# A change to a kernel

A Trainium2 kernel in raw Bass. Each change is traced through the code before it is run; then its result is given, and at the end why.

## The inputs

From the reference program:

~~~python
D_MODEL = 1024
BATCH = 1
SEQ = 512
DEPTH = 2
NORM_EPS = 1e-6
ROPE_BASE = 10000.0
RW_HEADS = 4
RW_HEAD_DIM = 64
RW_DIM = RW_HEADS * RW_HEAD_DIM
RW_DECAY_RANK = 32
RW_A_RANK = 32
RW_V_RANK = 32
RW_GATE_RANK = 64
RW_GN_EPS = 64e-5
RW_IN = 3 * RW_DIM + RW_DECAY_RANK + RW_A_RANK + RW_GATE_RANK
RET_HEADS = 4
RET_HEAD_DIM = 64
RET_DIM = RET_HEADS * RET_HEAD_DIM
RET_CHUNK = 128
RET_IN = 4 * RET_DIM
MLA_HEADS = 8
MLA_NOPE = 64
MLA_ROPE = 32
MLA_V = 64
MLA_Q_RANK = 384
MLA_KV_RANK = 256
MLA_DIM = MLA_HEADS * MLA_V
MLA_IN = MLA_Q_RANK + MLA_KV_RANK + MLA_ROPE
ATTN_BLOCK = 128
IN_DIM = RW_IN + RET_IN + MLA_IN
MIX_DIM = RW_DIM + RET_DIM + MLA_DIM
D_FF = -(-(8 * D_MODEL) // (3 * 256)) * 256
N_EVEN = (DEPTH + 1) // 2
N_ODD = DEPTH // 2
RG_WIDTH = D_MODEL
RG_HEADS = 8
RG_HEAD_DIM = RG_WIDTH // RG_HEADS
RG_CONV = 4
RG_C = 8.0
RG_CONV_LEFT = 2
SC_WIDTH = D_MODEL
SC_CONV = 3
SC_CONV_LEFT = 1
EVEN_IN = 2 * RG_WIDTH + 4 * SC_WIDTH
GLA_HEADS = 4
def setup_inputs(seed=0):
    out = dict(first_inputs(seed))
    for name, value in second_inputs(seed + 1).items():
        if name != "x":
            out[name + "_2"] = value
    return out
def setup_inputs(seed=0):
    import zlib
    import numpy as np
    out = dict(_drawn_inputs(seed))
    spreads = {}
    factors = {'rw_gn_b': 3.125,
     'rw_v0': 28.192,
     'mla_q_norm': 3.71,
     'rg_gate_b_2': 8.0,
     'rw_v1': 6.404,
     'rw_v2': 6.641}
    for name, (base, spread) in spreads.items():
        noise = np.random.default_rng([zlib.crc32(name.encode()), seed]).standard_normal(out[name].shape)
        drawn = base * np.exp(spread * noise) if base else spread * noise
        out[name] = jnp.asarray(drawn.astype(out[name].dtype))
    for name, factor in factors.items():
        out[name] = (out[name] * factor).astype(out[name].dtype)
    return out
~~~

## The kernel

This version passes the check below. Parts that the changes do not touch are left out, as marked.

~~~python
from contextlib import ExitStack
import numpy as np
import concourse.bass as bass
from concourse import mybir
ALU = mybir.AluOpType
ACT = mybir.ActivationFunctionType
F32 = mybir.dt.float32
F32R = mybir.dt.float32r
I32 = mybir.dt.int32
AX_X = mybir.AxisListType.X
P = 128
D = 1024
T = 512
NT = T // P
DT = D // P
DEPTH = 2
EPS = 1e-6
# ... lines 18 to 22 left out
RW_CHUNK = 64
NC = T // RW_CHUNK
HALF_E = float(np.exp(-0.5))
RET_H = 4
MLA_H, MLA_NOPE, MLA_ROPE, MLA_V = 8, 64, 32, 64
MLA_QK = MLA_NOPE + MLA_ROPE
QT, KVT = 3, 2
Q_RANK, KV_RANK = QT * P, KVT * P
# ... lines 31 to 34 left out
GLA_H, GLA_DV = 4, 256
GLA_CHUNK = 64
BANKS = 8
SLOTS = 2
SLOT = 2048
NEG = -3.0e38
# ... lines 41 to 47 stand in the diff
for _l in range(DEPTH):
    for _name, _n in (("attn_norm", DT), ("mu", RW_PA), ("w0", 2), ("a0", 2), ("k_k", 2), ("k_a", 2),
                      ("r_k", 2), ("gn_w", 2), ("gn_b", 2), ("v0", 2), ("q_norm", QT), ("kv_norm", KVT),
                      ("ffn_norm", DT)):
# ... lines 52 to 58 stand in the diff
CON = {}
def _con(name, n):
    CON[name] = (sum(c for _, c in CON.values()), n)
_con("ident", P)
# ... lines 63 to 71 stand in the diff
for _b in LEVELS:
    _con(f"lower_off{_b}", RW_CHUNK)
_con("ident_heads", RW_HD)
_con("rot_mla", P)
_con("decay", RET_H * T)
_con("carry", T)
NCON = sum(c for _, c in CON.values())
def constants():
    c = np.zeros((P, NCON), np.float32)
    def put(name, a):
        o, n = CON[name]
        c[:, o:o + n] = a
    i = np.arange(P)
    row, col = i[:, None], i[None, :]
    same = row // RW_CHUNK == col // RW_CHUNK
# ... lines 87 to 95 left out
    put("rot_ret", rot)
    rot = np.zeros((P, P))
    for m in range(P):
        if m % MLA_ROPE < 16:
            rot[m + 16, m] = -1.0
        else:
# ... lines 102 to 110 stand in the diff
    put("own_lower_pair", (at // 2 == to // 2) & (at > to))
    for b in LEVELS:
        put(f"lower_off{b}", (at // (2 * b) == to // (2 * b)) & (at // b > to // b))
    put("causal", np.where(np.arange(T)[None, :] <= row + T - P, 0.0, -NEG))
    inv = np.stack([
        np.float32(10000.0) ** (-(np.float32(2) * (i % 32).astype(np.float32)) / np.float32(64)),
# ... lines 117 to 141 left out
        for half in range(2):
# ... lines 143 to 162 left out
        for half in range(2):
            plan.append((f"odd_out{n}_{half}", 4 * T))
    return plan
def pack_slabs(x):
# ... lines 167 to 174 left out
        return np.concatenate([cols(w, s, P) for s in starts], axis=1)
    out = {}
    for l in range(DEPTH):
# ... lines 178 to 195 left out
        kv = x["mla_w_kv_up"][l].reshape(KV_RANK, MLA_H, MLA_NOPE + MLA_V)
# ... lines 197 to 208 left out
    for m in range(DT):
        xa, za, xb, gb, gc, zb = (n * D + m * P for n in range(6))
# ... lines 211 to 215 left out
    for n in range(4):
# ... lines 217 to 219 left out
        rows = x["odd_w_out_2"][0][n % 2 * 4 * P:(n % 2 + 1) * 4 * P]
        out[f"odd_out{n // 2}_{n % 2}"] = cols(rows, n // 2 * T, T)
    out["odd_lr"] = padded(w, 3072, 32, 0)
    return np.concatenate([out[name].ravel() for name, _ in slab_plan()])
def pack_gates(x):
    return np.ascontiguousarray(x["rg_gate_w_2"][0].reshape(4, DT, P, P).transpose(2, 1, 0, 3).reshape(P, DT, 4 * P))
def pack_params(x):
    a = np.zeros((P, NPAR), np.float32)
    def put(name, v):
        o, n = PAR[name]
        a[:, o:o + n] = v.reshape(n, P).T
# ... lines 231 to 240 left out
    put("even_post", x["even_norm_post_2"][0])
    put("conv_w", x["rg_conv_w_2"][0])
    put("conv_b", x["rg_conv_b_2"][0])
    put("gate_b", x["rg_gate_b_2"][0])
    put("lam", x["rg_lambda_2"][0])
# ... lines 246 to 252 stand in the diff
NSMALL = GLR + 2 * T
GATE_BIAS = 32
def pack_small(x):
    a = np.zeros((P, NSMALL), np.float32)
# ... lines 257 to 270 left out
        self.sem, self.value = None, 0
    def up(self, sem):
        self.given[id(sem)] = self.given.get(id(sem), 0) + 1
        self.sem, self.value = sem, self.given[id(sem)]
        return sem
    def next(self, sem, n=1):
        self.seen[id(sem)] = self.seen.get(id(sem), 0) + n
        return self.seen[id(sem)]
def two_blocks(nc, x_in, pos_in, slabs_in, par_in, small_in, gates_in, con_in, gain_in, out):
    with ExitStack() as ctx:
        def sb(name, shape, dt=F32):
            return ctx.enter_context(nc.sbuf_tensor(name, shape, dt))
        def sem(name):
            return ctx.enter_context(nc.semaphore(name))
# ... lines 285 to 289 left out
        ring_low = sb("ring_low", [P, SLOTS, SLOT], F32R)
        ring_high_plain = nc.alloc_sbuf_tensor_at("ring_high_plain", [P, SLOTS, SLOT], F32, offset=high_at)
        ring_low_plain = nc.alloc_sbuf_tensor_at("ring_low_plain", [P, SLOTS, SLOT], F32, offset=low_at)
# ... lines 293 to 303 left out
        stat = sb("stat", [P, 4, MLA_H * NT])
        rstd = sb("rstd", [P, T])
        rstd_token = sb("rstd_token", [P, NT])
        out_squares = sb("out_squares", [P, NT, 2])
        out_rstd = sb("out_rstd", [P, 3, NT])
        both_gains = sb("both_gains", [P, DT])
# ... lines 310 to 315 stand in the diff
        def R(t):
            return arena_split[:, t, :]
        def flat(t, n):
            return arena[:, t:t + n, :].rearrange("p a b -> p (a b)")
        def cst(name):
            o, n = CON[name]
            return con[:, o:o + n]
        def pr(name, m=0):
            o, _ = PAR[name]
            return par[:, o + m:o + m + 1]
# ... lines 326 to 331 left out
        slab_high_ready, slab_split = sem("slab_high_ready"), sem("slab_split")
        high_ready, parts_ready = sem("high_ready"), sem("parts_ready")
        slab_loaded = [sem(f"slab_loaded{i}") for i in range(SLOTS)]
        psum_ready, act_released, dve_released = sem("psum_ready"), sem("act_released"), sem("dve_released")
        act_done, dve_done, pool_done = sem("act_done"), sem("dve_done"), sem("pool_done")
# ... lines 337 to 389 left out
        ebuf_used = sem("ebuf_used")
        lam_exp_ready = sem("lam_exp_ready")
# ... lines 392 to 397 stand in the diff
        gla_o_used = sem("gla_o_used")
        stored = sem("stored")
        plan = slab_plan()
        slab_index = {name: n for n, (name, _) in enumerate(plan)}
        split_slabs = [name for name, _ in plan]
        split_index = {name: n for n, name in enumerate(split_slabs)}
# ... lines 404 to 418 left out
            return A((30, 47)[d])[:, 0, :]
        def ring_tile(side, n):
# ... lines 421 to 435 stand in the diff
            if j < 2:
                return trig[:, 2 * j + n, :]
# ... lines 438 to 450 left out
        def finished(key):
            return book[key][0] + 1
        def bank(key):
            return banks[book[key][0] % BANKS]
        def taken(key):
            _, who, count = book[key]
            return released[who], count
        block = ctx.enter_context(nc.Block())
        @block.tensor
        def _(pe):
            cnt = Count()
            def group(key, owner):
                n = len(order)
                if n >= BANKS:
                    _, who, count = book[order[n - BANKS]]
                    pe.wait_ge(released[who], count)
                owned[owner].append(key)
                book[key] = (n, owner, len(owned[owner]))
                order.append(key)
                return banks[n % BANKS]
# ... lines 471 to 486 left out
            def parts(highs, lows):
# ... lines 488 to 492 left out
            def gemm(key, owner, out_rows, weights, rights, step=None, N=T):
                b = group(key, owner)
                for k, (w, r) in enumerate(zip(weights, rights)):
                    if step:
                        step(k)
                    mm = pe.matmul(b[out_rows, 0:N], w, r, start=(k == 0), stop=(k == len(weights) - 1))
                mm.then_inc(psum_ready, 1)
# ... lines 500 to 502 left out
            rows = slice(0, P)
# ... lines 504 to 802 left out
            for l in range(DEPTH):
# ... lines 804 to 847 left out
                for half in range(2):
                    for j in range(half * FH, (half + 1) * FH):
                        if j == 0:
                            both = split_slab(f"gu{l}_0")
                            split_gemm(("up", l, 0), "dve", split_tiles(both, DT * P, DT), fn_parts, parts_step)
# ... lines 853 to 907 left out
            def gla_gates(hd):
# ... lines 909 to 911 left out
                for d in range(2):
                    b = group(("gz", hd, d), "dve")
                    o = GLR + d * T + hd * P
                    for j in range(NT):
                        js = slice(j * P, (j + 1) * P)
                        mm = pe.matmul(b[:, js], A(24)[0:GATE_BIAS + 1, 0, js], small[0:GATE_BIAS + 1, o:o + P],
                                       start=(j == 0), stop=(j == NT - 1))
                    mm.then_inc(psum_ready, 1)
# ... lines 920 to 931 stand in the diff
                    b = group(("gv", n, jj), "act")
                    for i in range(2):
# ... lines 934 to 938 left out
                if n == 0:
# ... lines 940 to 995 stand in the diff
                    b = group(("ht", j, n), "act")
# ... lines 997 to 1020 stand in the diff
            for n in range(2):
                w = []
                for half in range(2):
                    w += [[side[:, k * T:(k + 1) * T] for side in split_slab(f"odd_out{n}_{half}")] for k in range(4)]
                held = [group(("oo", j, n), "dve") for j in range(NT)]
                together = DT - 2 if n == 0 else 4
                for k in range(together):
                    if n == 0:
# ... lines 1029 to 1034 stand in the diff
                            parts_step(k)
                        mm = product(bk[:, :], token_mix(k, j), w[k], False, k == DT - 1)
# ... lines 1037 to 1040 left out
        def _(act):
            cnt = Count()
            f = act.activation
            def copy_out(key, dst, rows=slice(0, P), n=T, scale=1.0, func=ACT.Copy):
                act.wait_ge(psum_ready, finished(key))
                b = bank(key)
                f(dst, b[rows, 0:n], func, scale=scale).then_inc(cnt.up(act_released), 1)
            def inverse_root(key, to, n, eps=0):
                act.wait_ge(psum_ready, finished(key))
                b = bank(key)
                f(to, b[:, :], ACT.Ln, bias=epsilon[:, eps:eps + 1], scale=1.0 / n).then_inc(cnt.up(act_done), 1)
                act.wait_ge(cnt.sem, cnt.value)
                f(to, to, ACT.Exp, scale=-0.5).then_inc(cnt.up(act_released), 1)
            def inverse_length(key, to):
                act.wait_ge(psum_ready, finished(key))
                b = bank(key)
                f(to, b[:, :], ACT.Relu, bias=epsilon[:, 4:5]).then_inc(cnt.up(act_done), 1)
                act.wait_ge(cnt.sem, cnt.value)
                f(to, to, ACT.Ln, bias=epsilon[:, 2:3]).then_inc(cnt.up(act_done), 1)
                act.wait_ge(cnt.sem, cnt.value)
                f(to, to, ACT.Exp, scale=-0.5).then_inc(cnt.up(act_released), 1)
            splits = []
            def prepare(name, slabs=SLOTS):
                for n in range(len(splits), min(split_index[name] + slabs, len(split_slabs))):
                    slab, cols = plan[slab_index[split_slabs[n]]]
                    at = slab_index[slab]
                    act.wait_ge(slab_loaded[at % SLOTS], 16 * (at // SLOTS + 1))
                    if n >= SLOTS:
                        act.wait_ge(psum_ready, slab_group[slab_index[split_slabs[n - SLOTS]]] + 1)
                    f(ring_high[:, n % SLOTS, 0:cols], ring[:, at % SLOTS, 0:cols],
                      ACT.Copy).then_inc(cnt.up(slab_high_ready), 1)
                    splits.append(slab)
            def high(dst, src):
                f(R(dst), src, ACT.Copy).then_inc(cnt.up(high_ready), 1)
# ... lines 1075 to 1349 left out
            def outputs(name, tag, slab_of, base):
                for m in range(DT):
# ... lines 1352 to 1356 left out
                    f(A(49 + m % 2)[:, 0, :], A(base + m)[:, 0, :], ACT.Square).then_inc(cnt.up(square_ready), 1)
# ... lines 1358 to 1362 left out
            for m in range(DT):
                act.wait_ge(residual_ready, cnt.next(residual_ready))
                f(R(HN_HIGHS[m]), h[:, m, :], ACT.Copy, scale=pr("odd_pre", m)).then_inc(cnt.up(high_ready), 1)
                f(A(m)[:, 0, :], h[:, m, :], ACT.Square).then_inc(cnt.up(residual_square_ready), 1)
            inverse_root(("ss", "odd"), rstd[:, :], D)
            for m in range(4):
# ... lines 1369 to 1376 stand in the diff
                    f(z, bank(("gz", hd, d))[:, :], ACT.Abs).then_inc(cnt.up(act_done), 1)
                    act.wait_ge(cnt.sem, cnt.value)
                    f(z, z, ACT.Exp, scale=-1.0).then_inc(cnt.up(act_done), 1)
# ... lines 1380 to 1393 stand in the diff
                    gla_exps(n - 1)
                if n < 2:
                    gla_logs(n)
                if n == 0:
                    act.wait_ge(rstd_column_ready, cnt.next(rstd_column_ready))
                for jj in range(2):
                    act.wait_ge(psum_ready, finished(("gv", n, jj)))
                    b = bank(("gv", n, jj))
                    dst = A(8 + 4 * jj, 4).rearrange("p (i a) d -> p i (a d)", i=2)
                    for i in range(2):
                        ins = f(dst[:, i, n * 256:(n + 1) * 256], b[:, i * 256:(i + 1) * 256], ACT.Copy,
                                scale=rstd_token[:, 2 * jj + i:2 * jj + i + 1])
                        ins.then_inc(cnt.up(act_released if i else act_done), 1)
# ... lines 1407 to 1410 left out
            act.preload_act_table_set(ROOTS)
            def gla_kt(hd):
# ... lines 1413 to 1427 stand in the diff
                    high(16 + m, A(gla_mix(m))[:, 0, :])
            def tokens(j):
                for n in range(2):
                    copy_out(("ht", j, n), token_h(j, n))
            gla_kt(0)
            gla_logs(2)
# ... lines 1434 to 1442 stand in the diff
            tokens(2)
            gla_out(1)
            gla_kt(3)
            gla_inverse_root(1)
# ... lines 1447 to 1457 stand in the diff
                for j in range(NT):
                    act.wait_ge(psum_ready, finished(("oo", j, n)))
                    f(A(49)[:, 0, :], bank(("oo", j, n))[:, :], ACT.Square,
                      accum_out=out_squares[:, j, n:n + 1]).then_inc(cnt.up(out_square_ready), 1)
                    act.wait_ge(cnt.sem, cnt.value)
                    if n == 0:
                        f(out_rstd[:, 0, j:j + 1], out_squares[:, j, 0:1], ACT.Identity, bias=epsilon[:, 0:1],
                          scale=1.0 / D).then_inc(cnt.up(act_done), 1)
# ... lines 1466 to 1469 left out
                    else:
                        f(out_rstd[:, 1, j:j + 1], out_squares[:, j, 1:2], ACT.Ln, bias=out_rstd[:, 0, j:j + 1],
                          scale=1.0 / D).then_inc(cnt.up(act_done), 1)
                        act.wait_ge(cnt.sem, cnt.value)
                        f(out_rstd[:, 2, j:j + 1], out_rstd[:, 1, j:j + 1], ACT.Exp, scale=-0.5).then_inc(cnt.up(out_rstd_ready), 1)
        @block.vector
        def _(dve):
            cnt = Count()
            tt, stt, ts, cp = dve.tensor_tensor, dve.scalar_tensor_tensor, dve.tensor_scalar, dve.tensor_copy
            MUL, ADD, SUB, MAX, MIN = ALU.mult, ALU.add, ALU.subtract, ALU.max, ALU.min
            def sum_squares(before=None):
                acc = A(51)[:, 0, :]
                for m in range(DT):
# ... lines 1483 to 1490 left out
                    else:
                        cp(acc, sq).then_inc(cnt.up(sig), 1)
            def scaled(key, dst, rows=slice(0, P)):
                dve.wait_ge(psum_ready, finished(key))
                tt(dst, bank(key)[rows, :], rstd[rows, :], MUL).then_inc(cnt.up(dve_released), 1)
# ... lines 1496 to 1506 left out
            def prepare(name, slabs=SLOTS):
                for n in range(len(splits), min(split_index[name] + slabs, len(split_slabs))):
                    slab, cols = plan[slab_index[split_slabs[n]]]
                    at = slab_index[slab] % SLOTS
                    dve.wait_ge(slab_high_ready, cnt.next(slab_high_ready))
                    tt(ring_low[:, n % SLOTS, 0:cols], ring[:, at, 0:cols], ring_high[:, n % SLOTS, 0:cols].bitcast(F32),
                       SUB).then_inc(cnt.up(slab_split), 1)
                    splits.append(slab)
# ... lines 1515 to 1973 left out
            for m in range(DT):
# ... lines 1975 to 1991 left out
                last = m == DT - 1
# ... lines 1993 to 2008 left out
            def post_norm(tag, gain, signal, slab_of, base, pre=None):
# ... lines 2010 to 2012 left out
                dve.wait_ge(*taken(("ss", tag)))
                gained = []
                for m in range(DT + 2):
                    if m < DT:
                        y = A(base + m)[:, 0, :]
                        stt(y, y, pr(gain, m), A(52)[:, 0, :], MUL, MUL).then_inc(cnt.up(dve_done), 1)
# ... lines 2019 to 2025 left out
            dve.wait_ge(*taken(("ss", "odd")))
            cp(stat[:, 0, 0:1], stat[:, 1, 0:1]).then_inc(cnt.up(rstd_token_ready), 1)
            for m in range(8):
                dve.wait_ge(psum_ready, finished(("qk", m)))
                stt(A(m)[:, 0, :], bank(("qk", m))[:, :], P ** -0.5 if m < 4 else 1.0, rstd[:, :], MUL,
                    MUL).then_inc(cnt.up(dve_released), 1)
# ... lines 2032 to 2034 left out
            scaled("lr", A(24)[0:32, 0, :], slice(0, 32))
            norm_columns("odd")
            def gla_log_gates(hd):
                for d in range(2):
                    dve.wait_ge(gla_log_ready, cnt.next(gla_log_ready))
# ... lines 2040 to 2104 stand in the diff
            for n in range(4):
                prepare(f"odd_v{n}")
                if 1 <= n <= 2:
                    gla_decayed(n - 1)
                if n < 2:
                    gla_log_gates(n)
            for m in range(8):
# ... lines 2112 to 2131 stand in the diff
            def out_tile(j, n):
                return A(OUT_TILE + 2 * j + n)[:, 0, :]
            dve.wait_ge(gain_loaded, 16)
            for n in range(2):
                for j in range(NT):
                    dve.wait_ge(out_square_ready, cnt.next(out_square_ready))
                    tt(out_tile(j, n), bank(("oo", j, n))[:, :], A(OUT_GAIN + n)[:, 0, :], MUL).then_inc(cnt.up(dve_released), 1)
# ... lines 2139 to 2143 left out
                    else:
                        dve.wait_ge(cnt.sem, cnt.value)
                        dve.wait_ge(out_rstd_ready, cnt.next(out_rstd_ready))
                        for half in range(2):
                            y = out_tile(j, half)
                            stt(y, y, out_rstd[:, 2, j:j + 1], token_h(j, half), MUL, ADD).then_inc(cnt.up(output_ready), 1)
        @block.gpsimd
        def _(pool):
# ... lines 2152 to 2164 left out
            for l in range(DEPTH):
# ... lines 2166 to 2168 left out
                pool.tensor_copy(A(31, 8)[64:96], src.broadcast_to((32, 8, T))).then_inc(cnt.up(krope_spread), 1)
                pool.wait_ge(cnt.sem, cnt.value)
                v, first, gate = A(14, 2), A(8, 2), A(0, 2)
                pool.wait_ge(shifted_ready, cnt.next(shifted_ready))
                if l:
                    pool.tensor_tensor(first, first, v, ALU.subtract).then_inc(cnt.up(pool_done), 1)
# ... lines 2175 to 2188 left out
                end = decay_end[:, :, :].rearrange("p a c -> p (a c)")[:, :, None].broadcast_to((P, 2 * NC, RW_CHUNK))
# ... lines 2190 to 2272 left out
~~~

## The check

Each version is built for the chip and then run in the instruction-level simulator with its race detector on. The run must end, and the outputs must be finite and agree with the reference within bounds. A version can fail by a data race, a semaphore race, a deadlock, NaN or inf, wrong values, a read of memory that it has not written, or a refusal by the build. The simulator fills memory that was never written with NaN and refuses most reads of bytes that still belong to an earlier tile. The race detector takes semaphore waits and drains, with what follows from them, as order. Queue order serves between TensorE's matmuls and transposes, except in the row-tile case below; on another engine it does not order a compute instruction's write after an earlier compute instruction's read, whatever the distance. It also counts as data races, when nothing orders them, two engines on one PSUM bank and 32-partition quadrant, reads included; two matmuls from different row tiles of one tiling mode into one bank and quadrant; and two Pool instructions in which different Q7 cores both read or both write the same 16 partitions, the cores being counted from each operand's start partition. A wait on an engine's compute instruction covers its earlier compute instructions. Most reads of SBUF or PSUM bytes last written under another tensor's name are refused, padding included.

## Change 1, to the kernel above

~~~diff
--- before.py
+++ after.py
@@ -41,7 +41,6 @@
 TINY = 1e-24
 ROOTS = "natural_log_exp_and_others"
 LEVELS = (2, 4, 8, 16, 32)
-GLA_PARTS = ((0, 2), (1, 3), (5,), (4, 6))
 PAR = {}
 def _par(name, n):
     PAR[name] = (sum(c for _, c in PAR.values()), n)
@@ -52,7 +51,7 @@
         _par(f"{_name}{_l}", _n)
 _par("final_norm", DT)
 for _name, _n in (("even_pre", DT), ("even_post", DT), ("conv_w", 4 * DT), ("conv_b", DT), ("gate_b", 4 * DT),
-                  ("lam", 2 * DT), ("sc_w", 3 * DT), ("odd_pre", DT), ("odd_post", DT), ("b_gate", 2 * GLA_H),
+                  ("lam", 2 * DT), ("sc_w", 3 * DT), ("odd_pre", DT), ("odd_post", DT),
                   ("gla_norm", 2)):
     _par(_name, _n)
 NPAR = sum(c for _, c in PAR.values())
@@ -63,9 +62,10 @@
 _con("ones", P)
 _con("inv_freq", 2)
 FIRST_CON = 2 * P + 2
-for _name in ("ones64", "rot_ret", "upper", "lower",
-              ):
+for _name in ("ones64", "rot_ret", "gla_long"):
     _con(_name, P)
+for _name in ("gla_short", "sum_forward", "sum_backward"):
+    _con(_name, GLA_CHUNK)
 _con("causal", T)
 for _name in ("own_upper", "own_upper_strict", "own_upper_pair", "own_lower_pair"):
     _con(_name, RW_CHUNK)
@@ -102,9 +102,13 @@
             rot[m - 16, m] = 1.0
     put("rot_mla", rot)
     put("ident_heads", np.eye(P)[:, :RW_HD] + np.eye(P)[:, RW_HD:])
-    put("upper", same & (row <= col))
-    put("lower", same & (row >= col))
     at, to = (i % RW_CHUNK)[:, None], np.arange(RW_CHUNK)[None, :]
+    early = row < GLA_CHUNK
+    put("gla_long", np.where(early, row <= col, row >= col))
+    put("gla_short", np.where(early, at >= to, at <= to))
+    last, first = to == GLA_CHUNK - 1, to == 0
+    put("sum_forward", np.where(early, np.where(last, 1.0, -1.0 * (at > to)), at <= to))
+    put("sum_backward", np.where(early, at >= to, np.where(first, 1.0, -1.0 * (at < to))))
     put("own_upper", at <= to)
     put("own_upper_strict", at < to)
     put("own_upper_pair", (at // 2 == to // 2) & (at < to))
@@ -246,7 +250,6 @@
     put("sc_w", x["sc_conv_w_2"][0])
     put("odd_pre", x["odd_norm_pre_2"][0])
     put("odd_post", x["odd_norm_post_2"][0])
-    put("b_gate", x["gla_b_gate_2"][0])
     put("gla_norm", x["gla_norm_g_2"][0])
     return a
 LORA, V1, V2, GLR = 0, 2 * RW_DIM, 2 * RW_DIM + 64, 2 * RW_DIM + 64 + RW_DIM
@@ -310,6 +313,7 @@
         epsilon = sb("epsilon", [P, 5])
         decay_end = sb("decay_end", [P, 2, NC])
         gla_dec = sb("gla_dec", [P, 3, 2, NC])
+        gla_through = sb("gla_through", [P, 3, 2, NT])
         banks = [ctx.enter_context(nc.psum_tensor(f"bank{i}", [P, T], F32)) for i in range(BANKS)]
         def A(t, n=1):
             return arena[:, t:t + n, :]
@@ -392,6 +396,9 @@
         lam_ready = sem("lam_ready")
         gla_log_ready = sem("gla_log_ready")
         gate_ones_ready = sem("gate_ones_ready")
+        gla_exps_ready = sem("gla_exps_ready")
+        gla_reads_ready = sem("gla_reads_ready")
+        gla_states_ready = sem("gla_states_ready")
         gla_inputs_ready = sem("gla_inputs_ready")
         gla_pt_ready = sem("gla_pt_ready")
         gla_mix_ready = sem("gla_mix_ready")
@@ -421,15 +428,39 @@
             return side[:, n // 4, n % 4 * T:(n % 4 + 1) * T]
         def gla_t(hd, d, i):
             n = 3 * d + i
-            return ring_tile(ring_high_plain, n) if hd % 3 == 2 else A((25, 47)[hd % 3] + n)[:, 0, :]
+            if hd < 2:
+                return A((25, 47)[hd] + n)[:, 0, :]
+            if hd == 2:
+                return ring_tile(ring_high_plain, n)
+            return ring_tile(ring_low_plain, 4 * (1 - OUT_SLOT) + n) if n < 4 else A(34 + n)[:, 0, :]
+        def gla_pair(hd, d):
+            n = 3 * d + 1
+            if hd < 2:
+                return A((25, 47)[hd] + n, 2)
+            if hd == 2:
+                return ring_high_plain[:, n // 4, n % 4 * T:(n % 4 + 2) * T].rearrange("p (a b) -> p a b", b=T)
+            if d:
+                return A(34 + n, 2)
+            return ring_low_plain[:, 1 - OUT_SLOT, n * T:(n + 2) * T].rearrange("p (a b) -> p a b", b=T)
+        def gla_read(hd, d):
+            return A((25, 30)[d])[:, 0, :] if hd == 3 else gla_t(hd, d, 2)
+        def halves(ap):
+            return ap.rearrange("p (j s t) -> p j s t", s=2, t=GLA_CHUNK)
         def gv(j):
             return flat(8 + 2 * j, 2)
         def gla_state(hd, d, n):
-            o = (d * 7 + n - 1) * 256
+            o = (2 * (n - 1) + d) * 256
             if hd % 2:
-                return flat(35, 7)[:, o:o + 256]
-            return ring_low_plain[:, o // SLOT, o % SLOT:o % SLOT + 256]
-        GLA_KT, GLA_PT, GLA_O, GLA_SQ, GLA_DEV = 31, 33, 42, 44, 46
+                return flat(35, 3)[:, o:o + 256]
+            return ring_low_plain[:, OUT_SLOT, o:o + 256]
+        OUT_SLOT = split_index["odd_out0_0"] % SLOTS
+        GLA_KT, GLA_PT = 31, 33
+        def gla_out_tile(hd, eh):
+            return A((42, 40)[hd % 2] + eh)[:, 0, :]
+        def gla_square_tile(hd, eh):
+            return A((44, 26)[hd % 2] + eh)[:, 0, :]
+        def gla_root_tile(hd):
+            return A((46, 28)[hd % 2])[:, 0, :]
         def gla_mix(m):
             return m // 2 + 4 * (m % 2)
         def token_h(j, n):
@@ -920,12 +951,16 @@
             def gla_sums(hd):
                 for d in range(2):
                     pe.wait_ge(*taken(("gz", hd, d)))
-                    b = group(("gc", hd, d), "act")
+                ways = [group(("gc", hd, half), "act") for half in range(2)]
+                for d in range(2):
                     for j in range(NT):
-                        js = slice(j * P, (j + 1) * P)
-                        mm = pe.matmul(b[:, js], gla_t(hd, d, 0)[:, js], cst(("upper", "lower")[d]),
-                                       start=(j == 0), stop=(j == NT - 1))
-                    mm.then_inc(psum_ready, 1)
+                        for half, b in enumerate(ways):
+                            r = slice(GLA_CHUNK * half, GLA_CHUNK * (half + 1))
+                            o = (d * NT + j) * GLA_CHUNK
+                            mm = pe.matmul(b[:, o:o + GLA_CHUNK], gla_t(hd, d, 0)[r, j * P:(j + 1) * P],
+                                           cst(("sum_forward", "sum_backward")[d])[r], start=(d == 0 and j == 0),
+                                           stop=(d == 1 and j == NT - 1))
+                mm.then_inc(psum_ready, 2)
             gla_gates(0)
             for n in range(4):
                 for jj in range(2):
@@ -940,56 +975,61 @@
                     gla_gates(1)
             for n in range(4):
                 pair(f"odd_r{n}", [("gr", 2 * n), ("gr", 2 * n + 1)], ["act"] * 2)
-            def gla_squares(hd):
+            def gla_squares(hd, b=None):
+                b = b or group(("gss", hd), "act")
                 for eh in range(2):
                     pe.wait_ge(*taken(("go", hd, eh)))
-                gemm(("gss", hd), "act", rows, [cst("ones")] * 2, [A(GLA_SQ + eh)[:, 0, :] for eh in range(2)])
+                for eh in range(2):
+                    mm = pe.matmul(b[:, :], cst("ones"), gla_square_tile(hd, eh), start=(eh == 0), stop=(eh == 1))
+                mm.then_inc(psum_ready, 1)
             def gla_scores(hd):
+                long, short = (group(("gs", hd, n), "dve") for n in range(2))
+                early, late = slice(0, GLA_CHUNK), slice(GLA_CHUNK, P)
+                for j in range(NT):
+                    js = slice(j * P, (j + 1) * P)
+                    ss = slice(j * GLA_CHUNK, (j + 1) * GLA_CHUNK)
+                    queries = [gla_t(hd, d, 1)[:, js] for d in range(2)]
+                    keys = [gla_t(hd, d, 2)[:, js] for d in range(2)]
+                    pe.matmul(long[early, js], keys[0][:, early], queries[0], start=(j == 0), stop=(j == NT - 1))
+                    mm = pe.matmul(long[late, js], keys[1][:, late], queries[1], start=(j == 0), stop=(j == NT - 1))
+                    pe.matmul(short[early, ss], keys[1][:, early], queries[1][:, early], start=(j == 0), stop=(j == NT - 1))
+                    mm = pe.matmul(short[late, ss], keys[0][:, late], queries[0][:, late], start=(j == 0), stop=(j == NT - 1))
+                mm.then_inc(psum_ready, 2)
+            def gla_keys(hd):
                 pe.wait_ge(gla_inputs_ready, cnt.next(gla_inputs_ready))
-                for d in range(2):
-                    b = group(("gs", hd, d), "dve")
-                    for j in range(NT):
-                        js = slice(j * P, (j + 1) * P)
-                        mm = pe.matmul(b[:, js], gla_t(hd, d, 2)[:, js], gla_t(hd, d, 1)[:, js], start=(j == 0), stop=(j == NT - 1))
-                    mm.then_inc(psum_ready, 1)
                 for d in range(2):
                     b = group(("gkt", hd, d), "act")
                     for j in range(NT):
                         js = slice(j * P, (j + 1) * P)
                         mm = pe.transpose(b[:, js], gla_t(hd, d, 0)[:, js], cst("ident"))
                     mm.then_inc(psum_ready, 1)
-                if hd >= 2:
-                    gla_squares(hd - 2)
+            def gla_products(hd):
                 for d in range(2):
                     pe.wait_ge(*taken(("gkt", hd, d)))
-                for steps in GLA_PARTS:
-                    ways = [group(("gkv", hd, d, steps), "dve") for d in range(2)]
-                    for i, step in enumerate(steps):
-                        for d, b in enumerate(ways):
-                            c = step if d == 0 else NC - 1 - step
-                            j, r = c // 2, slice(64 * (c % 2), 64 * (c % 2) + 64)
-                            mm = pe.matmul(b[:, i * 256:(i + 1) * 256], A(GLA_KT + d)[r, 0, j * P:(j + 1) * P],
-                                           gv(j)[r, hd * 256:(hd + 1) * 256], start=(i == 0),
-                                           stop=(i == len(steps) - 1))
-                            if i == len(steps) - 1:
-                                mm.then_inc(psum_ready, 1)
+                for step in range(NT - 1):
+                    b = group(("gkv", hd, step), "dve")
+                    for d in range(2):
+                        j = step if d == 0 else NT - 1 - step
+                        mm = pe.matmul(b[:, d * 256:(d + 1) * 256], A(GLA_KT + d)[:, 0, j * P:(j + 1) * P],
+                                       gv(j)[:, hd * 256:(hd + 1) * 256], start=(d == 0), stop=(d == 1))
+                    mm.then_inc(psum_ready, 1)
             def gla_outputs(hd):
                 pe.wait_ge(gla_pt_ready, cnt.next(gla_pt_ready))
-                for d in range(2):
-                    pe.wait_ge(*taken(("gkv", hd, d, GLA_PARTS[-1])))
                 for eh in range(2):
                     b = group(("go", hd, eh), "act")
                     for j in range(NT):
                         js = slice(j * P, (j + 1) * P)
                         pe.matmul(b[:, js], gv(j)[:, hd * 256 + eh * P:hd * 256 + (eh + 1) * P], A(GLA_PT + hd % 2)[:, 0, js],
                                   start=(j == 0), stop=False)
-                    for n in range(1, NC):
+                    if eh == 0:
+                        pe.wait_ge(gla_reads_ready, cnt.next(gla_reads_ready))
+                        pe.wait_ge(*taken(("gkv", hd, NT - 2)))
+                    for n in range(1, NT):
                         for d in range(2):
-                            c = n if d == 0 else NC - 1 - n
-                            s = gla_state(hd, d, n)
-                            mm = pe.matmul(b[:, c * 64:(c + 1) * 64], s[:, eh * P:(eh + 1) * P],
-                                           gla_t(hd, d, 1)[:, c * 64:(c + 1) * 64], start=False,
-                                           stop=(n == NC - 1 and d == 1))
+                            j = n if d == 0 else NT - 1 - n
+                            js = slice(j * P, (j + 1) * P)
+                            mm = pe.matmul(b[:, js], gla_state(hd, d, n)[:, eh * P:(eh + 1) * P], gla_read(hd, d)[:, js],
+                                           start=False, stop=(n == NT - 1 and d == 1))
                     mm.then_inc(psum_ready, 1)
             def tokens(j):
                 for n in range(2):
@@ -997,24 +1037,34 @@
                     for i in range(4):
                         mm = pe.transpose(b[:, i * P:(i + 1) * P], h[:, 4 * n + i, j * P:(j + 1) * P], cst("ident"))
                     mm.then_inc(psum_ready, 1)
+            gla_keys(0)
             gla_scores(0)
+            gla_products(0)
             gla_gates(2)
             tokens(0)
+            gla_keys(1)
             gla_scores(1)
             gla_sums(2)
+            gla_products(1)
             gla_gates(3)
             tokens(1)
             gla_outputs(0)
+            gla_keys(2)
             gla_scores(2)
+            gla_squares(0)
             gla_sums(3)
             tokens(2)
             gla_outputs(1)
+            gla_products(2)
+            gla_keys(3)
+            gla_squares(1)
+            tokens(3)
             gla_scores(3)
-            tokens(3)
             gla_outputs(2)
+            gla_products(3)
             gla_squares(2)
             gla_outputs(3)
-            gla_squares(3)
+            last_squares = group(("gss", 3), "act")
             mix = parts([16 + k for k in range(DT)], [gla_mix(k) for k in range(DT)])
             def token_mix(k, j):
                 return [m[:, j * P:(j + 1) * P] for m in mix[k]]
@@ -1029,6 +1079,8 @@
                         parts_step(k)
                     for j, bk in enumerate(held):
                         product(bk[:, :], token_mix(k, j), w[k], k == 0, False)
+                    if n == 0 and k == 1:
+                        gla_squares(3, last_squares)
                 for j, bk in enumerate(held):
                     for k in range(together, DT):
                         if n == 0 and j == 0:
@@ -1369,8 +1421,6 @@
                 prepare(f"odd_qk{m}")
             prepare("odd_lr")
             def gla_logs(hd):
-                if hd == 3:
-                    act.wait_ge(psum_ready, finished(("go", 0, 1)))
                 for d in range(2):
                     act.wait_ge(psum_ready, finished(("gz", hd, d)))
                     z = gla_t(hd, d, 1)
@@ -1380,14 +1430,21 @@
                     act.wait_ge(cnt.sem, cnt.value)
                     f(z, z, ACT.Ln, bias=1.0).then_inc(cnt.up(gla_log_ready), 1)
             def gla_exps(hd):
+                for half in range(2):
+                    act.wait_ge(psum_ready, finished(("gc", hd, half)))
+                    for d in range(2):
+                        cum = bank(("gc", hd, half))[:, d * 256:(d + 1) * 256].rearrange("p (j t) -> p j t", t=GLA_CHUNK)
+                        end = GLA_CHUNK - 1 if d == 0 else 0
+                        f(halves(gla_t(hd, d, 1))[:, :, half, :], cum, ACT.Exp, scale=1 / 16.0).then_inc(cnt.up(act_done), 1)
+                        f(halves(gla_t(hd, d, 2))[:, :, half, :], cum, ACT.Exp, scale=-1 / 16.0).then_inc(cnt.up(act_done), 1)
+                        filled = cnt.value
+                        f(gla_dec[:, hd % 3, d, :].rearrange("p (j s) -> p j s", s=2)[:, :, half], cum[:, :, end],
+                          ACT.Exp, scale=1 / 16.0).then_inc(cnt.up(act_released if d else act_done), 1)
+                act.wait_ge(act_done, filled)
                 for d in range(2):
-                    act.wait_ge(psum_ready, finished(("gc", hd, d)))
-                    cum = bank(("gc", hd, d))
-                    end = RW_CHUNK - 1 if d == 0 else 0
-                    f(gla_t(hd, d, 1), cum[:, :], ACT.Exp, scale=1 / 16.0).then_inc(cnt.up(act_done), 1)
-                    f(gla_t(hd, d, 2), cum[:, :], ACT.Exp, scale=-1 / 16.0).then_inc(cnt.up(act_done), 1)
-                    f(gla_dec[:, hd % 3, d, :], cum[:, :].rearrange("p (c t) -> p c t", t=GLA_CHUNK)[:, :, end],
-                             ACT.Exp, scale=1 / 16.0).then_inc(cnt.up(act_released), 1)
+                    middle = GLA_CHUNK - 1 if d == 0 else GLA_CHUNK
+                    f(gla_pair(hd, d)[:, :, middle::P], cst("ones")[:, 0:2 * NT].rearrange("p (a j) -> p a j", a=2),
+                      ACT.Copy).then_inc(cnt.up(gla_exps_ready), 1)
             for n in range(4):
                 prepare(f"odd_v{n}")
                 if 1 <= n <= 2:
@@ -1413,15 +1470,15 @@
                 for d in range(2):
                     copy_out(("gkt", hd, d), A(GLA_KT + d)[:, 0, :])
             def gla_out(hd):
+                if hd >= 2:
+                    act.wait_ge(gla_o_used, cnt.next(gla_o_used))
                 for eh in range(2):
                     act.wait_ge(psum_ready, finished(("go", hd, eh)))
                     b = bank(("go", hd, eh))
-                    if hd and eh == 0:
-                        act.wait_ge(gla_o_used, cnt.next(gla_o_used))
-                    f(A(GLA_O + eh)[:, 0, :], b[:, :], ACT.Copy).then_inc(cnt.up(act_done), 1)
-                    f(A(GLA_SQ + eh)[:, 0, :], b[:, :], ACT.Square).then_inc(cnt.up(act_released), 1)
+                    f(gla_out_tile(hd, eh), b[:, :], ACT.Copy).then_inc(cnt.up(act_done), 1)
+                    f(gla_square_tile(hd, eh), b[:, :], ACT.Square).then_inc(cnt.up(act_released), 1)
             def gla_inverse_root(hd):
-                inverse_root(("gss", hd), A(GLA_DEV)[:, 0, :], GLA_DV)
+                inverse_root(("gss", hd), gla_root_tile(hd), GLA_DV)
             def gla_highs(hd):
                 act.wait_ge(gla_mix_ready, cnt.next(gla_mix_ready))
                 for m in (2 * hd, 2 * hd + 1):
@@ -1434,9 +1491,9 @@
             tokens(0)
             gla_kt(1)
             gla_exps(2)
+            gla_logs(3)
             tokens(1)
             gla_out(0)
-            gla_logs(3)
             gla_kt(2)
             gla_inverse_root(0)
             gla_exps(3)
@@ -1447,11 +1504,11 @@
             gla_highs(0)
             tokens(3)
             gla_out(2)
-            gla_inverse_root(2)
             gla_highs(1)
             prepare("odd_out0_0")
+            gla_inverse_root(2)
+            gla_out(3)
             gla_highs(2)
-            gla_out(3)
             gla_inverse_root(3)
             gla_highs(3)
             for n in range(2):
@@ -2040,65 +2097,65 @@
                     stt(gla_t(hd, d, 0), bank(("gz", hd, d))[:, :], 0.0, gla_t(hd, d, 1), MIN, SUB).then_inc(cnt.up(dve_released), 1)
             def gla_decayed(hd):
                 for d in range(2):
+                    dve.wait_ge(gla_exps_ready, cnt.next(gla_exps_ready))
                     kst, q, k = (gla_t(hd, d, i) for i in range(3))
                     dve.wait_ge(*taken(("qk", 7)))
-                    dve.wait_ge(*taken(("gc", hd, d)))
+                    if d == 0:
+                        dec = gla_dec[:, hd % 3, :, :].rearrange("p d (j s) -> p d j s", s=2)
+                        tt(gla_through[:, hd % 3, :, :], dec[:, :, :, 0], dec[:, :, :, 1], MUL).then_inc(cnt.up(dve_done), 1)
+                    tt(k, k, A(4 + hd)[:, 0, :], MUL).then_inc(cnt.up(dve_done), 1)
                     tt(q, q, A(hd)[:, 0, :], MUL).then_inc(cnt.up(dve_done), 1)
-                    tt(k, k, A(4 + hd)[:, 0, :], MUL).then_inc(cnt.up(dve_done), 1)
-                    dve.wait_ge(cnt.sem, cnt.value)
-                    end = gla_dec[:, hd % 3, d, :, None].broadcast_to((P, NC, GLA_CHUNK))
-                    ch = lambda ap: ap.rearrange("p (c t) -> p c t", t=GLA_CHUNK)
-                    tt(ch(kst), ch(k), end, MUL).then_inc(cnt.up(gla_inputs_ready if d else dve_done), 1)
-            def bc4(name):
-                return cst(name)[:, None, :].broadcast_to((P, NT, P))
-            def gla_states(hd):
+                    dve.wait_ge(dve_done, cnt.value - 1)
+                    to_end = gla_dec[:, hd % 3, d, 1 - d::2, None].broadcast_to((P, NT, P))
+                    ch = lambda ap: ap.rearrange("p (j t) -> p j t", t=P)
+                    tt(ch(kst), ch(k), to_end, MUL).then_inc(cnt.up(gla_inputs_ready if d else dve_done), 1)
+            def gla_reads(hd):
+                for d in range(2):
+                    from_start = gla_dec[:, hd % 3, d, d::2, None].broadcast_to((P, NT, P))
+                    ch = lambda ap: ap.rearrange("p (j t) -> p j t", t=P)
+                    tt(ch(gla_read(hd, d)), ch(gla_t(hd, d, 1)), from_start, MUL).then_inc(cnt.up(gla_reads_ready if d else dve_done), 1)
+            def gla_masked(hd):
                 f4 = lambda ap: ap.rearrange("p (j t) -> p j t", t=P)
                 pt = A(GLA_PT + hd % 2)[:, 0, :]
-                backward = A(47)[:, 0, :] if hd == 3 else ring_tile(ring_high_plain, 6)
+                within = (A(47)[:, 0, :] if hd == 3 else ring_tile(ring_high_plain, 6))[:, 0:256].rearrange(
+                    "p (j t) -> p j t", t=GLA_CHUNK)
                 if hd == 0:
                     dve.wait_ge(psum_ready, finished(("gr", 7)))
-                dve.wait_ge(psum_ready, finished(("gs", hd, 0)))
-                b = bank(("gs", hd, 0))
-                tt(f4(pt), f4(b[:, :]), bc4("upper"), MUL).then_inc(cnt.up(dve_released), 1)
-                dve.wait_ge(psum_ready, finished(("gs", hd, 1)))
-                b = bank(("gs", hd, 1))
-                tt(f4(backward), f4(b[:, :]), bc4("lower"), MUL).then_inc(cnt.up(dve_released), 1)
-                dve.wait_ge(cnt.sem, cnt.value)
-                tt(pt, pt, backward, ADD).then_inc(cnt.up(gla_pt_ready), 1)
-                for parts in (GLA_PARTS[0:2], GLA_PARTS[2:4]):
-                    kv = {}
-                    for steps in parts:
-                        for d in range(2):
-                            dve.wait_ge(psum_ready, finished(("gkv", hd, d, steps)))
-                            b = bank(("gkv", hd, d, steps))
-                            for i, step in enumerate(steps):
-                                kv[d, step] = b[:, i * 256:(i + 1) * 256], step == steps[-1]
-                    for step in sorted({step for steps in parts for step in steps}):
-                        dve.wait_ge(cnt.sem, cnt.value)
-                        for d in range(2):
-                            c = step if d == 0 else NC - 1 - step
-                            fresh, last = kv[d, step]
-                            new = gla_state(hd, d, step + 1)
-                            if step:
-                                ins = stt(new, gla_state(hd, d, step), gla_dec[:, hd % 3, d, c:c + 1], fresh, MUL, ADD)
-                            else:
-                                ins = cp(new, fresh)
-                            if last:
-                                ins.then_inc(cnt.up(dve_released), 1)
-                            else:
-                                ins.then_inc(cnt.up(dve_done), 1)
-                dve.wait_ge(cnt.sem, cnt.value)
+                for n in range(2):
+                    dve.wait_ge(psum_ready, finished(("gs", hd, n)))
+                tt(f4(pt), f4(bank(("gs", hd, 0))[:, :]), cst("gla_long")[:, None, :].broadcast_to((P, NT, P)),
+                   MUL).then_inc(cnt.up(dve_released), 1)
+                tt(within, bank(("gs", hd, 1))[:, 0:256].rearrange("p (j t) -> p j t", t=GLA_CHUNK),
+                   cst("gla_short")[:, None, :].broadcast_to((P, NT, GLA_CHUNK)), MUL).then_inc(cnt.up(dve_released), 1)
+                dve.wait_ge(cnt.sem, cnt.value)
+                for half in range(2):
+                    r = slice(GLA_CHUNK * half, GLA_CHUNK * (half + 1))
+                    own = halves(pt)[r, :, half, :]
+                    tt(own, own, within[r], ADD).then_inc(cnt.up(gla_pt_ready if half else dve_done), 1)
+            def gla_states(hd):
+                dve.wait_ge(psum_ready, finished(("gkv", hd, 0)))
+                both = (flat(35, 3) if hd % 2 else ring_low_plain[:, OUT_SLOT, :])[:, 0:512]
+                cp(both, bank(("gkv", hd, 0))[:, :]).then_inc(cnt.up(dve_released), 1)
+                for step in range(1, NT - 1):
+                    dve.wait_ge(psum_ready, finished(("gkv", hd, step)))
+                    dve.wait_ge(cnt.sem, cnt.value)
+                    b = bank(("gkv", hd, step))
+                    for d in range(2):
+                        j = step if d == 0 else NT - 1 - step
+                        stt(gla_state(hd, d, step + 1), gla_state(hd, d, step), gla_through[:, hd % 3, d, j:j + 1],
+                            b[:, d * 256:(d + 1) * 256], MUL, ADD).then_inc(cnt.up(dve_released if d else dve_done), 1)
             def gla_gated(hd):
                 dve.wait_ge(*taken(("gss", hd)))
                 for eh in range(2):
-                    o = A(GLA_O + eh)[:, 0, :]
-                    stt(o, o, pr("gla_norm", eh), A(GLA_DEV)[:, 0, :], MUL, MUL).then_inc(cnt.up(dve_done), 1)
+                    o = gla_out_tile(hd, eh)
+                    stt(o, o, pr("gla_norm", eh), gla_root_tile(hd), MUL, MUL).then_inc(cnt.up(dve_done), 1)
                 dve.wait_ge(cnt.sem, cnt.value)
                 for eh in range(2):
                     m = 2 * hd + eh
-                    tt(A(gla_mix(m))[:, 0, :], A(GLA_O + eh)[:, 0, :], A(16 + m)[:, 0, :], MUL).then_inc(cnt.up(gla_mix_ready if eh else dve_done), 1)
-                dve.wait_ge(cnt.sem, cnt.value)
-                cp(stat[:, 0, 0:1], stat[:, 1, 0:1]).then_inc(cnt.up(gla_o_used), 1)
+                    tt(A(gla_mix(m))[:, 0, :], gla_out_tile(hd, eh), A(16 + m)[:, 0, :], MUL).then_inc(cnt.up(gla_mix_ready if eh else dve_done), 1)
+                if hd < 2:
+                    dve.wait_ge(cnt.sem, cnt.value)
+                    cp(stat[:, 0, 0:1], stat[:, 1, 0:1]).then_inc(cnt.up(gla_o_used), 1)
             def gla_lows(hd):
                 for m in (2 * hd, 2 * hd + 1):
                     low(gla_mix(m), A(gla_mix(m))[:, 0, :], 16 + m)
@@ -2112,20 +2169,28 @@
                 if m % 2 == 0 and m < 6:
                     prepare(f"odd_r{m // 2}")
                 scale_bank(("gr", m))
+            gla_masked(0)
+            gla_reads(0)
             gla_states(0)
             gla_log_gates(2)
+            gla_masked(1)
+            gla_reads(1)
             gla_states(1)
             gla_decayed(2)
             gla_log_gates(3)
+            gla_masked(2)
+            gla_reads(2)
             gla_gated(0)
+            gla_decayed(3)
             gla_states(2)
-            gla_decayed(3)
             gla_gated(1)
+            gla_masked(3)
             gla_lows(0)
+            gla_reads(3)
             gla_states(3)
+            prepare("odd_out0_0")
+            gla_lows(1)
             gla_gated(2)
-            gla_lows(1)
-            prepare("odd_out0_0")
             gla_lows(2)
             gla_gated(3)
             gla_lows(3)
~~~

### Trace

1. The hunks, in order.
- `GLA_PARTS` and the `b_gate` parameter go. Constants `upper`/`lower` become `gla_long` (128 columns), `gla_short`, `sum_forward` and `sum_backward` (64 each). `gla_through` [P,3,2,4] and three semaphores are added.
- Tile maps: head 3 moves to `ring_low_plain` plus A(38), A(39). States shrink to six 256-column pieces. Out, square and root tiles alternate by head.
- PE: `gla_sums`, `gla_keys`, `gla_scores`, `gla_products`, `gla_outputs` and `gla_squares` are rewritten and reordered; `last_squares` is reserved early.
- ACT: `gla_exps` and `gla_out` change, and `gla_logs(3)` moves up without its `go` wait.
- DVE: `gla_decayed` changes, `gla_reads` and `gla_masked` are new, and `gla_states` and `gla_gated` change, with a new order.

2. Are the new sums correct? For forward early, column `to` holds -(sum of `at > to`), the log decay relative to token 63; column 63 holds the half's total. Late holds inclusive sums. Backward mirrors this around token 64. `end` is 63 or 0, so `gla_dec` receives each half's total. `middle::P` then puts 1.0 = exp(0) at 63+128j or 64+128j, four cells in each of two tiles, matching `ones[:, 0:8]` as (2,4). `to_end` takes index `1 - d::2` (late forward, early backward) and `from_start` takes `d::2`. Both are algebraically right.

3. Scores: `long` early is forward keys against 128 queries, mask row <= col; `long` late is backward, row >= col. `short` supplies backward early and forward late. Every pair s, t is covered and the diagonal appears in both directions, as with the old masks. Step `j` multiplies the state by `gla_through[j]`, the product of both halves; output block n uses state n, or NT-1-n backward. The values agree.

4. Do PSUM flags or row tiles break? `gla_sums` uses K=64 row tiles at 0 and 64, but half 0 writes `ways[0]` and half 1 `ways[1]`, so no bank is shared by two row tiles. Its start occurs once per bank; later columns find clear bits and overwrite. `long` and `short` start separately at partitions 0–63 and 64–127. The Trainium skill's PSUM page says `first_mm` clears bits per bank and written quadrant, so neither start clears the other's group.

5. `then_inc(psum_ready, 2)` covers two adjacent groups, so the count reaches the second index + 1 and `finished` stays aligned. The last matmul's completion covers the earlier ones by the check's rule. With `last_squares` at relative index 55 and `oo` at 56–59, the k==1 call raises the count before any `oo` finishes.

6. Owner order: ACT owns gkt0, ht0, gkt1, gc2, ht1, go0, gkt2, gss0, gc3, ht2, go1, gkt3, gss1, ht3, go2, gss2, go3, gss3, and its calls release in that order. In `gla_exps` only d==1 releases, once per half. DVE owns gs0, gkv0, gz2, gs1, gkv1, gz3, gs2, gkv2, gs3, gkv3, and its calls match.

7. Deadlock? With gkt0 at index 0, go0 at 24,25 needs 16 (gc2, `gla_exps(2)`) and 17 (gkv1, `gla_states(1)`), both earlier. go1 at 35,36 needs 27 (`gla_kt(2)`) and 28 (`gla_masked(2)`). gs3 at 45,46 needs gkv2, released in `gla_states(2)`, which follows `gla_decayed(3)`, itself fed by `gla_exps(3)` ahead of `tokens(2)`. go3 at 53,54 needs gs3. `together` is 6 for n=0, so k 0..5 needs only heads 0–2; head 3's squares are issued at k==1, before k=6. `gla_out(2)` takes the first `gla_o_used`, `gla_out(3)` the second, given by `gla_gated(0)` and `(1)`. No cycle appears.

8. Does `gla_reads` overwrite keys still in use? It writes `gla_t(hd, d, 2)`; the preceding `gla_masked` waits for `finished(("gs", hd, 1))`, and DVE's own earlier read in kst passes through `gla_inputs_ready`, PE, `psum_ready`. Head 3 writes A(25), A(30). A(30) was head 0's read tile, finished before gs3.

9. Do the ring regions collide? `prepare("odd_out0_0")` splits two slabs, touching both slots. ACT's ring_high writes follow `gla_out(2)`, hence go2, the last reader of head 2. DVE's ring_low writes take `slab_high_ready` after that, closing even states. Head 3's q in `ring_low_plain` is read last by DVE in `gla_reads(3)`; queue order would not suffice, yet `gla_states(3)` waits on `cnt.sem` after its `cp`, later than those reads. PE's reads there end with gs3. Writers and readers of these tiles use the plain name, and every tile is wholly rewritten first.

10. Alternating tiles: odd heads use A(40,41), squares A(26,27), root A(28), old head 0 tiles. `gla_out(1)` waits for go1, after outputs(0) on PE; DVE's reads of A(26) are ordered through `gla_reads_ready`. States 35–37 stay below A(38), A(39). `gla_out(3)` is closed by the second `gla_o_used`. KT: products(h) precedes keys(h+1) on PE for every h, so `gla_kt` finds its tile free. PT at A(33), A(34) is rewritten only after gs(h+2), issued after outputs(h).

11. Same-engine order: `dve.wait_ge(dve_done, cnt.value - 1)` names k's product, which kst reads; q's is covered later by `gla_inputs_ready`. In `gla_exps`, `wait_ge(act_done, filled)` covers all full writes before the middle cells. `gla_dec` slot 0 is reused by `gla_exps(3)` after go0, which needed `gla_reads(0)`; `gla_through` slot 0 is reused after gss0, which follows states(0).

12. Legality: `own` and `within[r]` start in the same quadrant, each DVE operation has at most one PSUM input, and K=64 operands share start partitions. Growth is 256 + 96 - 32 = 320 bytes per partition. Whether left-out lines still use `upper`, `lower`, `b_gate` or the old tile names is not shown; nothing printed does. The final output tiles' addresses are also left out.

13. No fault follows from the printed lines. The riskiest access is DVE's split into `ring_low` over head 3's q, closed by `dve.wait_ge(cnt.sem, cnt.value)` in `gla_states(3)` together with the gs3 wait. The forecast is that the version passes.

Verdict before the run: it passes the check (chance of passing: 82 in 100).

### Result

The version passed the check. It also gave the right result on a Trainium2 chip.

## Why change 1 passed

A near version failed with a data race:

~~~text
RaceCondition: Single-core race (core 0)
WRITE(ring_low) without proper synchronization with prior op READ(ring_low_plain_50) which is PE instruction #9917, but this WRITE is only synchronized with PE instructions through #9900.
Prior Instruction I-11580 :  PE Matmult out=[dt.float32@bank5_set+128:[[512, 128], [1, 128]]] in=[dt.float32@ring_low_plain_50_set+1152:[[4096, 128], [1, 128]], dt.float32@arena_set+18048:[[27136, 128], [1, 128]]] start_tensor_calc=False stop_tensor_calc=False tile_size=(128, 128) tile_position=(0, 0) 
[cut]
~~~

From that version to this one (the hunks that bear on the fault; 3 others are left out):

~~~diff
--- before.py
+++ after.py
@@ -443,4 +443,6 @@
                 return A(34 + n, 2)
             return ring_low_plain[:, 1 - OUT_SLOT, n * T:(n + 2) * T].rearrange("p (a b) -> p a b", b=T)
+        def gla_read(hd, d):
+            return A((25, 30)[d])[:, 0, :] if hd == 3 else gla_t(hd, d, 2)
         def halves(ap):
             return ap.rearrange("p (j s t) -> p j s t", s=2, t=GLA_CHUNK)
@@ -1024,5 +1029,5 @@
                             j = n if d == 0 else NT - 1 - n
                             js = slice(j * P, (j + 1) * P)
-                            mm = pe.matmul(b[:, js], gla_state(hd, d, n)[:, eh * P:(eh + 1) * P], gla_t(hd, d, 2)[:, js],
+                            mm = pe.matmul(b[:, js], gla_state(hd, d, n)[:, eh * P:(eh + 1) * P], gla_read(hd, d)[:, js],
                                            start=False, stop=(n == NT - 1 and d == 1))
                     mm.then_inc(psum_ready, 1)
@@ -2108,5 +2114,5 @@
                     from_start = gla_dec[:, hd % 3, d, d::2, None].broadcast_to((P, NT, P))
                     ch = lambda ap: ap.rearrange("p (j t) -> p j t", t=P)
-                    tt(ch(gla_t(hd, d, 2)), ch(gla_t(hd, d, 1)), from_start, MUL).then_inc(cnt.up(gla_reads_ready if d else dve_done), 1)
+                    tt(ch(gla_read(hd, d)), ch(gla_t(hd, d, 1)), from_start, MUL).then_inc(cnt.up(gla_reads_ready if d else dve_done), 1)
             def gla_masked(hd):
                 f4 = lambda ap: ap.rearrange("p (j t) -> p j t", t=P)
~~~

The easiest place to break is `ring_low`, which serves as head 3's scratch and then takes the output weights. DVE's `prepare("odd_out0_0")` follows ACT's `slab_high_ready`, which ACT raises after `gla_out(2)` but before `gla_out(3)`. DVE therefore knows head 2's outputs and head 3's scores are done, but not `go` of head 3.

The line that keeps it right is `return A((25, 30)[d])[:, 0, :] if hd == 3 else gla_t(hd, d, 2)`. In the near version the operand was `gla_t(3, 0, 2)`, ring columns 1024 to 1535. The message's reader takes `ring_low_plain` at 1152 (1024 + 128, block 1) and arena 18048 = 35·512 + 128, the second half of `gla_state(3, 0, 1)`. That is a `gla_outputs(3)` matmul with `eh` = 1, #9917, while the write reached only #9900. The message does not print the writer; it is likely DVE's `tt(ring_low[...])`.

Here PE's ring reads for head 3 end with `gs`, awaited in `gla_masked(3)`. DVE's own last read of q, in `gla_reads(3)`, is covered by `dve.wait_ge(cnt.sem, cnt.value)` in `gla_states(3)`. The deciding rule is the check's: with no drain between, a compute instruction's overwrite on an engine other than TensorE needs a wait that covers the earlier read.

The trace in hindsight. The forecast was right. Step 9 decided it, with "PE's reads there end with gs3", resting on step 8's move of head 3's read operand to A(25) and A(30). The near version's message shows what happens when those reads last until `gla_outputs(3)`.

The recount agrees: relative indices 0 to 55 up to `("gss", 3)` and 56 to 59 for the first `oo` groups, and 256 + 96 - 32 = 320 bytes.

Step 12 left open whether left-out lines still use removed names, and the addresses of the final output tiles. The pass settles both for the simulator; the separate chip run gave the right result.

To carry over. When scratch tiles share a buffer with a later weight prefetch, list the last reader of each tile on every engine and check that a wait before the prefetch's write covers it. Here the outputs matmul, not the scores, was the near version's last reader.
